# A change to a kernel

A Trainium2 kernel in raw Bass. Each change is traced through the code before it is run; then its result is given, and at the end why.

## The inputs

From the reference program:

~~~python
D_MODEL = 1024
BATCH = 1
SEQ = 256
DEPTH = 2
N_MIXERS = 2
SSM_GROUP = 16
SSM_GROUPS = D_MODEL // SSM_GROUP
SSM_STATE = 64
DT_MIN = 1e-3
DT_MAX = 1e-1
SSM_C_STD = 0.5
SB_HEADS = 16
SB_HEAD_DIM = D_MODEL // SB_HEADS
Q_BLOCK = 128
FFN_HIDDEN = -(-8 * D_MODEL // (3 * 256)) * 256
DEEPNORM_ALPHA = (2 * DEPTH) ** 0.25
DEEPNORM_BETA = (8 * DEPTH) ** -0.25
LN_EPS = 1e-5
N_SSM_LAYERS = (DEPTH + 1) // 2
N_SB_LAYERS = DEPTH // 2
ATT_HEADS = 8
ATT_KV_HEADS = 2
ATT_HEAD_DIM = 64
ATT_GROUP = ATT_HEADS // ATT_KV_HEADS
WINDOW = 128
ATT_BLOCK = 128
ROPE_DIM = ATT_HEAD_DIM // 4
ROPE_THETA = 500000.0
M_HEADS = 4
M_QK_DIM = 64
M_V_DIM = 128
M_CHUNK = 64
D_FF = 4 * D_MODEL
EPS = 1e-6
ATT_Q_W = ATT_HEADS * ATT_HEAD_DIM
ATT_KV_W = ATT_KV_HEADS * ATT_HEAD_DIM
M_QK_W = M_HEADS * M_QK_DIM
M_V_W = M_HEADS * M_V_DIM
IN_WIDTHS = (ATT_Q_W, ATT_KV_W, ATT_KV_W, M_QK_W, M_QK_W, M_V_W, M_V_W, 2 * M_HEADS, 2 * D_MODEL)
D_IN = sum(IN_WIDTHS)
def setup_inputs(seed=0):
    out = dict(first_inputs(seed))
    for name, value in second_inputs(seed + 1).items():
        if name != "x":
            out[name + "_2"] = value
    return out
def setup_inputs(seed=0):
    import zlib
    import numpy as np
    out = dict(_drawn_inputs(seed))
    spreads = {}
    factors = {'ssm_a_re': 8.0,
     'norm_mix_2': 2.983,
     'att_q_norm_2': 8.0,
     'att_k_norm_2': 8.0,
     'att_sinks_2': 5.766,
     'm_head_norm_2': 6.953}
    for name, (base, spread) in spreads.items():
        noise = np.random.default_rng([zlib.crc32(name.encode()), seed]).standard_normal(out[name].shape)
        drawn = base * np.exp(spread * noise) if base else spread * noise
        out[name] = __import__('jax').numpy.asarray(drawn.astype(out[name].dtype))
    for name, factor in factors.items():
        out[name] = (out[name] * factor).astype(out[name].dtype)
    return out
~~~

## The kernel

This version passes the check below. Parts that the changes do not touch are left out, as marked.

~~~python
from contextlib import ExitStack
import numpy as np
import concourse.bass as bass
from concourse import mybir
F32 = mybir.dt.float32
F32R = mybir.dt.float32r
I32 = mybir.dt.int32
ACT = mybir.ActivationFunctionType
ALU = mybir.AluOpType
AX = mybir.AxisListType.X
LN_EXP = "natural_log_exp_and_others"
P = 128
T = 256
D = 1024
KT = D // P
FFN = 2816
FF = 4096
ALPHA = 4.0 ** 0.25
LN_EPS, RMS_EPS = 1e-5, 1e-6
RING = 3
CH = 2048
HALF = CH // 2
SG, SH, SP, SL = 64, 16, 64, 8
SC = T // SL
SB_HEADS, HD = 16, 64
# ... lines 26 to 33 left out
CONST = {}
# ... lines 35 to 39 left out
def constants():
# ... lines 41 to 59 left out
    half = rd // 2
# ... lines 61 to 64 left out
    for b in (0, HD):
        for f in range(half):
            rot[b + half + f, b + f] = -1.0
            rot[b + f, b + half + f] = 1.0
        cos[b:b + half], cos[b + half:b + rd] = np.cos(ang), np.cos(ang)
        sin[b:b + half], sin[b + half:b + rd] = np.sin(ang), np.sin(ang)
# ... lines 71 to 83 left out
    put("sgn", sgn)
    return c
class Count:
    def __init__(self):
        self.n = 0
    def one(self):
        self.n += 1
# ... lines 91 to 100 stand in the diff
        return lambda i: [v[:, :, bass.ds(i * 256 + col, 256)]]
    def pair(m, gate):
        v = m.rearrange("(k p) (two n) -> two p k n", p=P, two=2)
        return lambda i: [v[1 - gate, :, :, bass.ds(i * P, P)], v[gate, :, :, bass.ds(i * P, P)]]
    def kt2(m):
        v = m.rearrange("(c k p) n -> p c k n", k=2, p=P)
        return lambda i: [v[:, bass.ds(i, 1), :, :]]
    def branch(a, m):
        va = a.rearrange("(k p) n -> p k n", p=P)
        vm = m.rearrange("(k p) n -> p k n", p=P)
        return lambda i: [(va, vm)[i % 2][:, :, 512 * (i // 2):512 * (i // 2) + 512]]
# ... lines 112 to 124 stand in the diff
               Gemm(f"o{l}", 2, "kt8", "sig_o", kt8(win, 1792), x=4 + 2 * l),
               Gemm(f"gates{l}", 8, "kt8", "sig_g", kt8(win, IN_QKVO + IN_IF), x=4 + 2 * l, layer=l),
# ... lines 127 to 133 stand in the diff
    for g in gs:
        g.c0, g.bank0 = c, bank
        g.gated0, g.act0, g.relu0, g.resid0 = cnt["gated"], cnt["act"], cnt["relu"], cnt["resid"]
        g.in_hid = prev_hid0 if prev else 0
        if g.evac in ("copy", "sig_o", "sig_g"):
            cnt["act"] += g.n
        elif g.evac == "gated":
            cnt["gated"] += g.n
        elif g.evac == "relu2":
            cnt["relu"] += g.n
        elif g.evac == "resid":
            cnt["resid"] += 4
        before = cnt["hid"]
# ... lines 147 to 153 stand in the diff
        if g.name.startswith("gates"):
            cnt["hid"] += 8
        prev_hid0, prev = before, g
        g.run0 = 0
        c += g.n
        if g.shape == "kt8":
            bank += g.n
# ... lines 161 to 164 left out
def stack(nc, w, out):
    gemms, n_chunks = plan(w)
    G = {g.name: g for g in gemms}
    ctx = ExitStack()
    with ctx:
# ... lines 170 to 174 left out
        for name, size in [("const", 4 * N_CONST), ("vec", 512), ("misc", 3072), ("raw", 4 * CH * RING),
                           ("wh", 4 * CH * RING), ("wl", 4 * CH * RING), ("res", 8192), ("xh", 8192), ("xl", 8192),
# ... lines 177 to 187 left out
        res = sb("res", [P, KT, T], "res")
        x_hi = sb("x_hi", [P, KT, T], "xh", 0, F32R)
        x_lo = sb("x_lo", [P, KT, T], "xl", 0, F32R)
        hid_hi = sb("hid_hi", [P, 32, T], "hh", 0, F32R)
        hid_lo = sb("hid_lo", [P, 32, T], "hl", 0, F32R)
        xn = sb("xn", [P, KT, T], "xc")
        sqr = sb("sqr", [P, 2, 512], "sq")
        gate_sb = sb("gate_sb", [P, RING, 512], "sg")
        prod = sb("prod", [P, 512], "zt")
        rstd = sb("rstd", [P, T], "rstd")
        vec_rows = sb("vec_rows", [108, P], "misc")
        vec = sb("vec", [P, 108], "vec")
        PS = ctx.enter_context(nc.psum_tensor("PS", [P, 8, 512], F32))
        acc = PS[:, 4:8, :]
        def C(name, rows=P):
            a, n = CONST[name]
            return const[0:rows, a:a + n]
        def column(kind, l, k):
            first = {"ln_mix_g": 0, "ln_mix_b": 16, "ln_ffn_g": 32, "ln_ffn_b": 48, "norm_mix": 64,
                     "norm_ffn": 80}
            if kind in first:
                c = first[kind] + 8 * l + k
            else:
                c = {"head": 96 + 4 * l + k, "q_norm": 104 + l, "k_norm": 106 + l}[kind]
            return vec[:, c:c + 1]
        ident = C("ident")
        a_count, v_count = Count(), Count()
        sems = {}
        def S(name):
            if name not in sems:
                sems[name] = ctx.enter_context(nc.semaphore(name))
            return sems[name]
        raw_ready = [S(f"raw_ready{s}") for s in range(RING)]
        act_step, dve_step = S("act_step"), S("dve_step")
        hi_done, lo_dve, lo_pool = S("hi_done"), S("lo_dve"), S("lo_pool")
        chunk_done = S("chunk_done")
        sig_done, z_done = S("sig_done"), S("z_done")
        act_done, relu_done, u_done = S("act_done"), S("relu_done"), S("u_done")
# ... lines 226 to 232 stand in the diff
            mid = max(n - head - tail, 0)
            turns = mid // RING
            if turns >= 2:
                with eng.Fori(0, turns) as t:
                    for k in range(RING):
                        body(t * RING + (head + k), (head + k) % RING, t + (head + k) // RING)
                start = head + turns * RING
            else:
                start = head
            for i in range(start, n):
                body(i, i % RING, i // RING)
        def load_chunk(eng, g, idx, k):
            j = g.c0 + idx
            s = (g.c0 + k) % RING
            if not isinstance(j, int) or j >= RING:
# ... lines 248 to 250 left out
            if g.shape == "kt2":
                src = srcs[0].rearrange("p c k n -> p (c k) n")
                parts = [src[:, 0:1, :], src[:, 1:2, :]]
                dst = raw[s][:, :].rearrange("p (k n) -> p k n", k=2)
                dsts = [dst[:, 0:1, :], dst[:, 1:2, :]]
            elif g.evac == "gated":
                parts = srcs
                dst = raw[s][:, :].rearrange("p (k m n) -> p m k n", k=8, m=2)
                dsts = [dst[:, 0], dst[:, 1]]
            else:
                kt = 8 if g.shape == "kt8" else 4
                parts = [srcs[0][:, 0:kt // 2, :], srcs[0][:, kt // 2:kt, :]]
                dst = raw[s][:, :].rearrange("p (k n) -> p k n", k=kt)
# ... lines 264 to 266 left out
        def split_hi(act, c, k, turn):
            s = (c + k) % RING
            act.wait_ge(raw_ready[s], turn * 32 + ((c + k) // RING + 1) * 32)
            nc.scalar.activation(w_hi[s][:, :], raw[s][:, :], ACT.Copy).then_inc(hi_done, 1)
        def split_lo(eng, c, idx, k, half, done):
# ... lines 272 to 275 left out
            e.tensor_tensor(w_lo[s][:, cols], raw[s][:, cols], w_hi[s][:, cols].bitcast(F32),
                              ALU.subtract).then_inc(done, 1)
        def base_of(g):
            return {"gated": (z_done, g.gated0), "relu2": (relu_done, g.relu0), "resid": (resid_done, g.resid0),
                    }.get(g.evac, (act_done, g.act0))
        def gemm_head(g):
            return 3 if base_of(g)[1] == 0 else 1
        def gemm_tensor(pe, g, only=None):
            drained, first = base_of(g)
            def three(dst, lhs_hi, lhs_lo, r_hi, r_lo, start, stop):
                nc.tensor.matmul(dst, lhs_hi, r_hi, start=start, stop=False, skip_group_check=True)
                nc.tensor.matmul(dst, lhs_hi, r_lo, start=False, stop=False, skip_group_check=True)
                return nc.tensor.matmul(dst, lhs_lo, r_hi, start=False, stop=stop, skip_group_check=True)
            def body(idx, k, turn):
                s = (g.c0 + k) % RING
                head = isinstance(idx, int)
                pe.wait_ge(lo_dve, idx + (g.c0 + 1))
                pe.wait_ge(lo_pool, idx + (g.c0 + 1))
                if g.shape == "kt8":
                    bank = (g.bank0 + k) % RING
                    if g.evac == "sig_g":
                        pe.wait_ge(drained, idx + first)
                    elif not head or idx + g.run0 >= RING:
# ... lines 299 to 333 stand in the diff
                    lo = w_lo[s][:, :].rearrange("p (k m n) -> p k m n", k=2, m=8)
                    for kt in range(2):
                        a = hid_hi[:, bass.ds(idx * 2 + kt, 1), :].rearrange("p a t -> p (a t)")
                        b = hid_lo[:, bass.ds(idx * 2 + kt, 1), :].rearrange("p a t -> p (a t)")
                        for m in range(8):
# ... lines 339 to 344 stand in the diff
                return
            chunk_loop(pe, g.n, gemm_head(g) if g.shape == "kt8" else (4 if g.shape == "kt4" else 1),
                       1 if g.shape == "kt2" else 0, body)
        def gemm_scalar(act, g):
            def body(idx, k, turn):
                bank = (g.bank0 + k) % RING
                act.wait_ge(chunk_done, idx + (g.c0 + 1))
                if g.evac == "gated":
                    nc.scalar.activation(gate_sb[:, k, 0:T], PS[:, bank, T:2 * T], g.func).then_inc(sig_done, 1)
                elif g.evac == "relu2":
                    if not isinstance(idx, int) or g.relu0 + idx >= RING:
                        act.wait_ge(u_done, idx + (g.relu0 - 2))
                    nc.scalar.activation(gate_sb[:, k, :], PS[:, bank, :], ACT.Relu).then_inc(relu_done, 1)
                elif g.evac == "copy":
                    nc.scalar.activation(proj(g, idx), PS[:, bank, :], ACT.Copy, scale=g.scale).then_inc(act_done, 1)
                elif g.evac == "sig_o":
                    nc.scalar.activation(sig_o[:, bass.ds(idx * 2, 2), :].rearrange("p a t -> p (a t)"),
                                         PS[:, bank, :], ACT.Sigmoid).then_inc(act_done, 1)
                if not isinstance(idx, int) or g.c0 + idx + RING < n_chunks:
                    split_hi(act, g.c0 + RING, k, turn)
            chunk_loop(act, g.n, 3 if g.evac == "relu2" and g.relu0 == 0 else 0,
                       RING if g.c0 + g.n == n_chunks else 0, body)
        def gates_drain(act, g, idx):
            act.wait_ge(chunk_done, g.c0 + idx + 1)
            nc.scalar.activation(sig_g[:, 2 * idx:2 * idx + 2, :].rearrange("p a t -> p (a t)"), PS[:, 0, :],
                                 ACT.Copy).then_inc(act_done, 1)
# ... lines 371 to 374 left out
        def gates_sigmoid(act, g):
            act.wait_ge(act_done, g.act0 + g.n)
            for t in (0, 8, 4, 12):
                v = sig_g[:, t:t + 4, :].rearrange("p a t -> p (a t)")
                nc.scalar.activation(v, v, ACT.Sigmoid).then_inc(sigg_done, 1)
        def gemm_vector(dve, g):
            def body(idx, k, turn):
                bank = (g.bank0 + k) % RING
                if g.evac == "gated":
                    n = idx + (g.gated0 + 1)
                    dve.wait_ge(sig_done, n)
                    if not isinstance(idx, int) or n > 1:
                        dve.wait_ge(hid_done, idx + g.hid0)
                    hi = hid_hi[:, bass.ds(idx, 1), :].rearrange("p a t -> p (a t)")
                    lo = hid_lo[:, bass.ds(idx, 1), :].rearrange("p a t -> p (a t)")
                    nc.vector.tensor_tensor(prod[:, 0:T], PS[:, bank, 0:T], gate_sb[:, k, 0:T],
                                            ALU.mult).then_inc(z_done, 1)
                    dve.wait_ge(z_done, n)
                    nc.vector.tensor_copy(hi, prod[:, 0:T]).then_inc(gated_hi, 1)
                    dve.wait_ge(gated_hi, n)
                    nc.vector.tensor_tensor(lo, prod[:, 0:T], hi.bitcast(F32), ALU.subtract).then_inc(hid_done, 1)
                elif g.evac == "relu2":
                    n = idx + (g.relu0 + 1)
                    dve.wait_ge(relu_done, n)
                    dve.wait_ge(hid_done, idx + g.hid0)
                    hi = hid_hi[:, bass.ds(idx * 2, 2), :].rearrange("p a t -> p (a t)")
                    lo = hid_lo[:, bass.ds(idx * 2, 2), :].rearrange("p a t -> p (a t)")
                    nc.vector.tensor_tensor(prod[:, :], gate_sb[:, k, :], gate_sb[:, k, :],
                                            ALU.mult).then_inc(u_done, 1)
                    dve.wait_ge(u_done, n)
                    nc.vector.tensor_copy(hi, prod[:, :]).then_inc(relu_hi, 1)
                    dve.wait_ge(relu_hi, n)
# ... lines 407 to 412 stand in the diff
                elif g.evac == "mix" and idx % 2 == 1:
                    mix_vector(dve, g, idx // 2)
                if not isinstance(idx, int) or g.c0 + idx + RING < n_chunks:
                    if g.shape == "kt2" and isinstance(idx, int) and idx == g.n - 1:
                        sum_resid(dve, g)
                    split_lo(dve, g.c0 + RING, idx, k, 0, lo_dve)
                elif g.shape == "kt2" and idx == g.n - 1:
                    sum_resid(dve, g)
# ... lines 421 to 460 stand in the diff
        LN_VEC = [("ln_mix_g", "ln_mix_b", 0), ("ln_ffn_g", "ln_ffn_b", 0), ("ln_mix_g", "ln_mix_b", 1),
                  ("ln_ffn_g", "ln_ffn_b", 1)]
        RMS_VEC = [("norm_mix", 0), ("norm_ffn", 0), ("norm_mix", 1), ("norm_ffn", 1)]
        def x_index(n):
            return n + 1 if n < 3 else n
        def res_wait(eng, n, q):
            if n < 4:
                eng.wait_ge(resid_done, 4 * n + q + 1)
            elif n == 4:
# ... lines 470 to 475 stand in the diff
                    if kt % 2 == 0:
                        res_wait(pe, n, kt // 2)
                    last = nc.tensor.matmul(PS[:, 3, 0:T], C("mean_d"), res[:, kt, :], start=kt == 0, stop=kt == KT - 1)
                last.then_inc(mean_ready, 1)
# ... lines 480 to 486 stand in the diff
                elif kt % 2:
                    last.then_inc(sq_used, 1)
        def norm_scalar(act, n):
            nc.scalar.preload_act_table_set(LN_EXP)
            src = xn if n < 4 else res
            for q in range(4):
                if n < 4:
                    act.wait_ge(centred, 4 * n + q + 1)
                else:
                    res_wait(act, n, q)
                if q >= 2:
                    act.wait_ge(sq_used, 3 * n + q - 1)
                nc.scalar.activation(sqr[:, q % 2, :], src[:, 2 * q:2 * q + 2, :].rearrange("p a t -> p (a t)"),
# ... lines 500 to 506 stand in the diff
            if n in (0, 2):
# ... lines 508 to 520 stand in the diff
                for q in range(4):
                    nc.vector.tensor_tensor(xn[:, 2 * q:2 * q + 2, :], res[:, 2 * q:2 * q + 2, :],
                                            PS[:, 3, 0:T].unsqueeze(1).to_broadcast([P, 2, T]),
                                            ALU.subtract).then_inc(centred, 1)
# ... lines 525 to 541 stand in the diff
        sb_soft = [sb(f"sb_soft{i}", [P, 2, 384], "sg" if i == 0 else "extra", 0) for i in range(2)]
        sb_nl = [sb(f"sb_nl{i}", [P, 2, 384], "extra", 3072 * (i + 1)) for i in range(2)]
        sb_w = [sb(f"sb_w{i}", [P, 2, 384], "sg" if i == 0 else "sq", 3072 if i == 0 else 0) for i in range(2)]
        vt_ready, vt_done, z_ready, nl_done = S("vt_ready"), S("vt_done"), S("z_ready"), S("nl_done")
        soft_done, cum_ready, w_done, o_ready = S("soft_done"), S("cum_ready"), S("w_done"), S("o_ready")
        sb_hi, sb_raw = S("sb_hi"), S("sb_raw")
        PAIRS = SB_HEADS // 2
        def z_banks(hp):
            return PS[:, 2 * (hp % 2):2 * (hp % 2) + 2, :]
        def sb_tensor(pe):
            pe.wait_ge(act_done, G["v"].act0 + G["v"].n)
            for half in range(2):
                for f in range(8):
                    last = nc.tensor.transpose(PS[:, 4 + 2 * half + f // 4, (f % 4) * P:(f % 4 + 1) * P],
                                               v_feat[:, f, half * P:(half + 1) * P], ident)
# ... lines 557 to 579 left out
            def outputs(hp):
# ... lines 581 to 583 left out
                if hp >= 2:
                    pe.wait_ge(hid_done, G["v"].hid0 + hp - 1)
# ... lines 586 to 601 left out
        def sb_scalar(act):
            nc.scalar.preload_act_table_set(LN_EXP)
            for i in range(4):
                act.wait_ge(vt_ready, i + 1)
                nc.scalar.activation(v_tok[:, i // 2, 512 * (i % 2):512 * (i % 2) + 512], PS[:, 4 + i, :],
                                     ACT.Copy).then_inc(vt_done, 1)
            for it in range(PAIRS + 1):
                if it < PAIRS:
# ... lines 610 to 613 left out
                    nc.scalar.activation(a[:, :, :], z_banks(it)[:, :, 0:384], ACT.Abs).then_inc(act_step, 1)
                    a_count.one()
                    act.wait_ge(act_step, a_count.n)
                    nc.scalar.activation(a[:, :, :], a[:, :, :], ACT.Exp, scale=-1.0).then_inc(act_step, 1)
                    a_count.one()
                    act.wait_ge(act_step, a_count.n)
                    nc.scalar.activation(a[:, :, :], a[:, :, :], ACT.Ln, bias=1.0).then_inc(soft_done, 1)
# ... lines 621 to 626 left out
        def sb_vector(dve):
            keep = C("sb_keep").unsqueeze(1).to_broadcast([P, 2, P])
            for it in range(PAIRS + 2):
                if it < PAIRS:
# ... lines 631 to 634 left out
                    nc.vector.scalar_tensor_tensor(out=nl[:, :, :], in0=z_banks(it)[:, :, 0:384], scalar=0.0,
                                                   in1=sb_soft[it % 2][:, :, :], op0=ALU.max, op1=ALU.add).then_inc(dve_step, 1)
# ... lines 637 to 642 left out
                if it >= 2:
# ... lines 644 to 646 left out
                    nc.vector.tensor_copy(hid_hi[:, hp, :], o).then_inc(sb_hi, 1)
                    dve.wait_ge(sb_hi, hp + 1)
                    nc.vector.tensor_tensor(hid_lo[:, hp, :], o, hid_hi[:, hp, :].bitcast(F32),
                                            ALU.subtract).then_inc(hid_done, 1)
# ... lines 651 to 746 left out
        def s5_tensor(pe):
# ... lines 748 to 774 left out
            pe.wait_ge(xt_done, KT)
# ... lines 776 to 855 left out
        def s5_scalar(act):
# ... lines 857 to 869 left out
            nc.scalar.activation(tab_c[0][:, :, :].rearrange("p g h -> p (g h)").rearrange("p (a b) -> p a b", a=2),
                                 PS[:, 4:6, :], ACT.Identity, scale=sgn[:, 1:2]).then_inc(tabs_done, 1)
            nc.scalar.activation(tab_c[1][:, :, :].rearrange("p g h -> p (g h)").rearrange("p (a b) -> p a b", a=2),
                                 PS[:, 6:8, :], ACT.Copy, scale=-1.0).then_inc(tabs_done, 1)
            act.wait_ge(ld_x, 16)
            for i in range(2):
                nc.scalar.activation(x_group[:, 32 * i:32 * i + 32, :].rearrange("c g (t h) -> c t g h", h=SH),
                                     x_chunk[:, :, 512 * i:512 * i + 512].rearrange("c t (g h) -> c t g h", h=SH),
                                     ACT.Copy).then_inc(grouped, 1)
            for f in range(KT):
                act.wait_ge(xt_ready, f // 2 * 2 + 2)
                nc.scalar.activation(res[:, f, :].rearrange("p (c t) -> p c t", t=SL), by_token(f), ACT.Copy).then_inc(xt_done, 1)
            for i in range(4):
                act.wait_ge(u_ready, i + 1)
                nc.scalar.activation(u_in[:, 16 * i:16 * i + 16, :].rearrange("p g c -> p (g c)"), PS[:, 4 + i, :],
                                     ACT.Copy).then_inc(u_done5, 1)
            act.wait_ge(vec_t, 1)
            nc.scalar.activation(vec[:, :], PS[:, 4, 0:108], ACT.Copy).then_inc(vec_done, 1)
            for b in range(NB):
                for q in range(4):
# ... lines 890 to 893 left out
                    nc.scalar.activation(s_in[:, 4 * q:4 * q + 4, :].rearrange("p g c -> p (g c)"), PS[:, 2 + n % 2, :],
                                         ACT.Copy).then_inc(e_done, 1)
                for q in range(4):
                    n = 4 * b + q
                    act.wait_ge(k_ready, n + 1)
                    nc.scalar.activation(kern[32 * b:32 * b + SH, 4 * q:4 * q + 4, :].rearrange("h g c -> h (g c)"),
                                         PS[0:SH, n % 2, :], ACT.Copy).then_inc(k_done, 1)
# ... lines 901 to 903 left out
            for b in range(2):
                for two in range(2):
                    for ri in range(2):
                        ins = nc.scalar.activation(dv[SP * two:SP * two + SP, ri, b], ds[SP * ri:SP * ri + SP, b, :, two, :],
                                                   ACT.Copy)
            ins.then_inc(din_act, 1)
# ... lines 910 to 912 left out
            nc.scalar.activation(st[0:SP, 0], rn[0:SP, 0], ACT.Copy).then_inc(st_act, 1)
            nc.scalar.activation(st[SP:P, 1], rn[SP:P, 1], ACT.Copy).then_inc(st_act, 1)
            def mixer_out(f):
# ... lines 916 to 921 left out
                nc.scalar.activation(x_hi[:, f, :], gelu[:, f, :], ACT.Copy).then_inc(xh_done, 1)
            for f in range(KT):
                act.wait_ge(y_ready, 2 * f + 1)
                nc.scalar.activation(*y_places(2 * f), ACT.Copy).then_inc(y_act, 1)
# ... lines 926 to 933 left out
        def y_places(q):
            src = y_bank(q).rearrange("c (g t h) -> c g t h", g=4, h=SH)
            dst = y_chunk[:, :, 4 * q * SH:4 * (q + 1) * SH].rearrange("c t (g h) -> c g t h", h=SH)
# ... lines 937 to 942 left out
        def s5_pool(pool):
# ... lines 944 to 951 left out
            for b in range(NB - 1):
# ... lines 953 to 959 left out
                Q.tensor_tensor(lag_b[b][:, :, :, :], lag_b[b][:, :, :, :], tmp_lag[:, :, :, :], ALU.add).then_inc(lag_step, 1)
        def s5_vector(dve):
# ... lines 962 to 976 left out
            V.tensor_scalar(kk, th, float(1 / (2 * np.pi)), magic, ALU.mult, ALU.add).then_inc(dve_step, 1)
            dve.wait_ge(dve_step, v_count.one())
            V.tensor_scalar(kk, kk, -magic, None, ALU.add).then_inc(dve_step, 1)
            dve.wait_ge(dve_step, v_count.one())
            V.scalar_tensor_tensor(out=r, in0=kk, scalar=-two_pi_hi, in1=th, op0=ALU.mult, op1=ALU.add).then_inc(dve_step, 1)
            dve.wait_ge(dve_step, v_count.one())
            V.scalar_tensor_tensor(out=r, in0=kk, scalar=-two_pi_lo, in1=r, op0=ALU.mult, op1=ALU.add).then_inc(dve_step, 1)
# ... lines 984 to 989 left out
            V.tensor_scalar(ca, ar, -1.0, float(np.pi / 2), ALU.mult, ALU.add).then_inc(arg_cos, 1)
# ... lines 991 to 999 left out
            nr, den, t0, t1, cr, ci = (tb[:, i, :] for i in (13, 14, 15, 16, 17, 18))
            cis = tb[:, 19, :]
            lb_im = pow_im[:, 1, :]
            V.tensor_scalar(nr, pow_re[:, 1, :], -1.0, None, ALU.add).then_inc(dve_step, 1)
# ... lines 1004 to 1006 left out
            V.tensor_tensor(t0, li, li, ALU.mult).then_inc(dve_step, 1)
            dve.wait_ge(dve_step, v_count.one())
            V.tensor_tensor(den, den, t0, ALU.add).then_inc(dve_step, 1)
# ... lines 1010 to 1012 left out
            V.tensor_tensor(t0, nr, lr, ALU.mult).then_inc(dve_step, 1)
# ... lines 1014 to 1016 left out
            V.tensor_tensor(t0, t0, t1, ALU.add).then_inc(dve_step, 1)
            dve.wait_ge(dve_step, v_count.one())
            V.tensor_tensor(cr, t0, den, ALU.mult).then_inc(dve_step, 1)
            dve.wait_ge(dve_step, v_count.one())
            V.tensor_tensor(t0, lb_im, lr, ALU.mult).then_inc(dve_step, 1)
# ... lines 1022 to 1024 left out
            V.tensor_tensor(t0, t0, t1, ALU.subtract).then_inc(dve_step, 1)
            dve.wait_ge(dve_step, v_count.one())
            V.tensor_tensor(ci, t0, den, ALU.mult).then_inc(dve_step, 1)
# ... lines 1028 to 1032 left out
            for lo, n in ((1, 1), (1, 2), (1, 4)):
                top = lo + n - 1
                src = slice(1, n + 1)
                dst = slice(top + 1, top + n + 1)
# ... lines 1037 to 1044 left out
                V.tensor_tensor(pow_re[:, dst, :], ta, tb2, ALU.subtract).then_inc(dve_step, 1)
# ... lines 1046 to 1050 left out
                V.tensor_tensor(pow_im[:, dst, :], ta, tb2, ALU.add).then_inc(dve_step, 1)
# ... lines 1052 to 1076 left out
            V.tensor_tensor(tab_b[0][:, :, :], tmp_b[0][:, :, :], tmp_b[1][:, :, :], ALU.add).then_inc(tabb_done, 1)
# ... lines 1078 to 1082 left out
            V.tensor_tensor(tab_b[1][:, :, :], tmp_b[0][:, :, :], tmp_b[1][:, :, :], ALU.subtract).then_inc(tabb_done, 1)
# ... lines 1084 to 1086 left out
            for b in range(NB):
# ... lines 1088 to 1096 left out
                V.tensor_tensor(so, so, tv, ALU.add).then_inc(sout_done, 1)
# ... lines 1098 to 1107 left out
            V.tensor_tensor(last_lag, last_lag, tv, ALU.add).then_inc(lag_last, 1)
# ... lines 1109 to 1112 left out
            for b in range(2, 4):
                for two in range(2):
                    for ri in range(2):
                        ins = V.tensor_copy(dv[SP * two:SP * two + SP, ri, b], ds[SP * ri:SP * ri + SP, b, :, two, :])
            ins.then_inc(din_dve, 1)
# ... lines 1118 to 1120 left out
            def advance(c):
# ... lines 1122 to 1124 left out
                V.tensor_tensor(scan_r[:, :, :], scan_q[:, :, 0, :], scan_q[:, :, 1, :], ALU.add).then_inc(scan_s, 1)
                dve.wait_ge(scan_s, c + 1)
                V.tensor_tensor(run[:, bass.ds(c + 1, 1), :, :].rearrange("p a r g -> p (a r) g"), scan_r[:, :, :],
                                d_in[:, bass.ds(c, 1), :, :].rearrange("p a r g -> p (a r) g"),
                                ALU.add).then_inc(scan_n, 1)
# ... lines 1130 to 1145 left out
            for f in range(KT):
                dve.wait_ge(xh_done, f + 1)
                V.tensor_tensor(x_lo[:, f, :], gelu[:, f, :], x_hi[:, f, :].bitcast(F32), ALU.subtract).then_inc(xl_done, 1)
# ... lines 1149 to 1196 left out
        def hyb_tensor(pe, l):
            g = G[f"gates{l}"]
            hid0 = g.hid0
            MMr = dict(skip_group_check=True)
            pe.wait_ge(act_done, g.act0)
# ... lines 1202 to 1262 left out
            def outputs(p):
                pe.wait_ge(pt_done, AP_ * l + p + 1)
                if p >= 1:
                    pe.wait_ge(hid_done, hid0 + p)
# ... lines 1267 to 1334 left out
        def hyb_scalar(act, l):
            g = G[f"gates{l}"]
            nc.scalar.preload_act_table_set(LN_EXP)
            act.wait_ge(act_done, g.act0)
            if l == 0:
                act.wait_ge(vec_done, 1)
                for i in range(2):
                    nc.scalar.activation(q_gain[:, i:i + 1], column("q_norm", i, 0), ACT.Copy,
                                         scale=HD ** -0.5).then_inc(gain_done, 1)
            nc.scalar.activation(qk_buf[:, :, :], ztile[:, 0:5, :], ACT.Square).then_inc(qsq_done, 1)
            act.wait_ge(gi_done, l + 1)
            nc.scalar.activation(nlf_t[:, :, :], gate_if[:, :, MH:2 * MH], ACT.Abs).then_inc(act_step, 1)
            a_count.one()
            act.wait_ge(act_step, a_count.n)
            nc.scalar.activation(nlf_t[:, :, :], nlf_t[:, :, :], ACT.Exp, scale=-1.0).then_inc(act_step, 1)
            a_count.one()
            act.wait_ge(act_step, a_count.n)
            nc.scalar.activation(nlf_t[:, :, :], nlf_t[:, :, :], ACT.Ln, bias=1.0).then_inc(soft_f, 1)
            act.wait_ge(vtm_ready, l + 1)
            nc.scalar.activation(va_tok[:, :, :].rearrange("p t d -> p (t d)"), PS[:, 1, 0:T], ACT.Copy).then_inc(va_done, 1)
            for t in range(2):
                nc.scalar.activation(vm_tok[:, t, :], PS[:, 2 + t, :], ACT.Copy).then_inc(va_done, 1)
            eps = const[:, CONST["sgn"][0] + 3:CONST["sgn"][0] + 4]
            act.wait_ge(qss_ready, l + 1)
            flat = qk_buf[:, :, :].rearrange("p a t -> p (a t)")
            nc.scalar.activation(flat[:, 0:1024].rearrange("p (a b) -> p a b", a=2), PS[:, 4:6, :], ACT.Ln, bias=eps).then_inc(act_step, 1)
            a_count.one()
            nc.scalar.activation(flat[:, 1024:1280], PS[:, 6, 0:T], ACT.Ln, bias=eps).then_inc(act_step, 1)
            a_count.one()
            act.wait_ge(act_step, a_count.n)
            nc.scalar.activation(flat, flat, ACT.Exp, scale=-0.5).then_inc(qrs_done, 1)
# ... lines 1366 to 1368 left out
            for it in range(AP_ + 1):
                if it < AP_:
                    n = AP_ * l + it
                    act.wait_ge(mx_done, n + 1)
                    for hd in range(2):
                        for blk in range(2):
                            cols = slice(0, P) if blk == 0 else slice(P, 384)
                            nc.scalar.activation(a_prob[it % 2][:, hd, cols], PS[:, 4 + 2 * (it % 2) + hd, cols], ACT.Exp,
                                                 bias=neg_m[:, it, hd, blk:blk + 1],
# ... lines 1378 to 1381 left out
                if it >= 1:
# ... lines 1383 to 1386 left out
                    nc.scalar.activation(a_probT[:, :, :], PS[:, 2:4, 0:384], ACT.Copy).then_inc(pt_done, 1)
                if 1 <= it < AP_:
                    gates_hi(act, g, it + 1)
            def bounds(h):
# ... lines 1391 to 1396 left out
                nc.scalar.activation(m_exp[h % 2][:, 0:T], d[:, 0:T], ACT.Exp, bias=a_col[:, 0, h:h + 1]).then_inc(x_done, 1)
                nc.scalar.activation(m_exp[h % 2][:, T:384], d[:, T:384], ACT.Exp, bias=a_col[:, 1, h:h + 1]).then_inc(x_done, 1)
# ... lines 1399 to 1402 left out
            for h in range(MH):
# ... lines 1404 to 1413 left out
                if h >= 1:
                    act.wait_ge(hid_done, g.hid0 + 4 + h)
                nc.scalar.activation(m_rs[:, :], PS[:, 1, 0:T], ACT.Ln, bias=eps).then_inc(act_step, 1)
                a_count.one()
                act.wait_ge(act_step, a_count.n)
                nc.scalar.activation(m_rs[:, :], m_rs[:, :], ACT.Exp, scale=-0.5).then_inc(hrs_done, 1)
# ... lines 1420 to 1422 left out
        def hyb_vector(dve, l):
# ... lines 1424 to 1428 left out
            V.tensor_tensor(gate_if[:, :, :], PS[:, 7, 0:2 * IN_IF].rearrange("p (t f) -> p t f", t=2),
                            gate_bias[:, IN_IF * l:IN_IF * l + IN_IF].unsqueeze(1).to_broadcast([P, 2, IN_IF]),
                            ALU.add).then_inc(gi_done, 1)
# ... lines 1432 to 1435 left out
            V.tensor_tensor(nlf[:, :, :], nlf[:, :, :], nlf_t[:, :, :], ALU.add).then_inc(nlf_done, 1)
# ... lines 1437 to 1444 left out
            V.tensor_tensor(qk_rot[:, :, :], ztile[:, 0:5, :], C("cos").unsqueeze(1).to_broadcast([P, 5, T]), ALU.mult).then_inc(dve_step, 1)
# ... lines 1446 to 1452 left out
            V.tensor_tensor(qk_buf[:, 4, :], PS[:, 6, 0:T], C("sin"), ALU.mult).then_inc(dve_step, 1)
            dve.wait_ge(dve_step, v_count.one())
            V.tensor_tensor(qk_rot[:, :, :], qk_rot[:, :, :], qk_buf[:, :, :], ALU.add).then_inc(dve_step, 1)
# ... lines 1456 to 1475 left out
            def normalise(p):
# ... lines 1477 to 1483 left out
                for hd in range(2):
                    for blk in range(2):
                        pr = a_prob[p % 2][:, hd, 0:P] if blk == 0 else a_prob[p % 2][:, hd, P:384]
                        ins = V.tensor_scalar(pr, pr, p_inv[:, p, hd, blk:blk + 1], None, ALU.mult)
# ... lines 1488 to 1545 left out
                V.scalar_tensor_tensor(out=m_out[:, :], in0=hm_raw[:, h % 2, :], scalar=column("head", l, h),
                                       in1=m_rs[:, :], op0=ALU.mult, op1=ALU.mult).then_inc(dve_step, 1)
# ... lines 1548 to 1665 left out
~~~

## The check

Each version is built for the chip and then run in the instruction-level simulator with its race detector on. The run must end, and the outputs must be finite and agree with the reference within bounds. A version can fail by a data race, a semaphore race, a deadlock, NaN or inf, wrong values, a read of memory that it has not written, or a refusal by the build. The simulator fills memory that was never written with NaN and refuses most reads of bytes that still belong to an earlier tile.

## Change 1, to the kernel above

~~~diff
--- before.py
+++ after.py
@@ -91,10 +91,11 @@
         return self.n
 class Gemm:
     def __init__(self, name, n, shape, evac, src, x=None, func=None, alpha=None, per=None, scale=None, layer=None,
-                 half=False):
+                 half=False, normed=0, order=0):
         self.name, self.n, self.shape, self.evac, self.src = name, n, shape, evac, src
         self.x, self.func, self.alpha, self.per = x, func, alpha, per
         self.scale, self.layer, self.half = scale, layer, half
+        self.normed, self.order = normed, order
 def plan(w):
     def kt8(m, col=0):
         v = m.rearrange("(k p) n -> p k n", p=P)
@@ -112,13 +113,13 @@
     gs = [Gemm("glu", 8, "kt8", "gated", pair(w["ssm_w_glu"][0], 1), x=0, func=ACT.Sigmoid),
           Gemm("ssm_out", 4, "kt8", "resid", kt8(w["ssm_w_out"][0]), alpha=ALPHA),
           Gemm("gu0", 22, "kt8", "gated", pair(w["ffn_w_gu"][0], 0), x=1, func=ACT.Silu),
-          Gemm("down0", 11, "kt2", "resid", kt2(w["ffn_w_down"][0]), alpha=ALPHA, per=1),
+          Gemm("down0", 11, "kt2", "resid", kt2(w["ffn_w_down"][0]), alpha=ALPHA, per=1, normed=KT),
           Gemm("q", 4, "kt8", "copy", kt8(w["sb_w_qkv"][0]), x=2, scale=HD ** -0.5),
           Gemm("k", 4, "kt8", "copy", kt8(w["sb_w_qkv"][0], D), x=2, scale=1.0),
           Gemm("v", 4, "kt8", "copy", kt8(w["sb_w_qkv"][0], 2 * D), x=2, scale=1.0),
-          Gemm("sb_out", 4, "kt8", "resid", kt8(w["sb_w_o"][0]), alpha=ALPHA),
+          Gemm("sb_out", 4, "kt8", "resid", kt8(w["sb_w_o"][0]), alpha=ALPHA, normed=2 * KT),
           Gemm("gu1", 22, "kt8", "gated", pair(w["ffn_w_gu"][1], 0), x=3, func=ACT.Silu),
-          Gemm("down1", 11, "kt2", "resid", kt2(w["ffn_w_down"][1]), alpha=ALPHA, per=1)]
+          Gemm("down1", 11, "kt2", "resid", kt2(w["ffn_w_down"][1]), alpha=ALPHA, per=1, normed=3 * KT, order=1)]
     for l in range(2):
         win = w["w_in_2"][l]
         gs += [Gemm(f"in{l}", 7, "kt8", "copy", kt8(win), x=4 + 2 * l, scale=1.0),
@@ -127,7 +128,7 @@
                Gemm(f"mix{l}", 4, "kt4", "mix", branch(w["w_att_branch_2"][l], w["w_m_branch_2"][l]), layer=l),
                Gemm(f"out{l}", 4, "kt8", "resid", kt8(w["w_out_2"][l]), alpha=1.0, half=True),
                Gemm(f"ff1_{l}", 16, "kt8", "relu2", kt8(w["w_ff1_2"][l]), x=5 + 2 * l),
-               Gemm(f"ff2_{l}", 16, "kt2", "resid", kt2(w["w_ff2_2"][l]), alpha=1.0, per=2)]
+               Gemm(f"ff2_{l}", 16, "kt2", "resid", kt2(w["w_ff2_2"][l]), alpha=1.0, per=2, order=2 + l)]
     c = bank = 0
     cnt = {"gated": 0, "act": 0, "relu": 0, "resid": 0, "hid": 0, "seq": 0}
     prev = None
@@ -147,7 +148,7 @@
         if g.evac in ("gated", "relu2"):
             cnt["hid"] += g.n
         elif g.evac == "mix":
-            cnt["hid"] += 2
+            cnt["hid"] += 4
         g.hid0 = before
         if g.name == "v":
             cnt["hid"] += 8
@@ -226,7 +227,7 @@
         resid_done, mix_done = S("resid_done"), S("mix_done")
         gated_hi, relu_hi, hid_done = S("gated_hi"), S("relu_hi"), S("hid_done")
         xh_done, xl_done = S("xh_done"), S("xl_done")
-        sigg_done = S("sigg_done")
+        sigg_done, mix_ready, acc_done = S("sigg_done"), S("mix_ready"), S("acc_done")
         def chunk_loop(eng, n, head, tail, body):
             for i in range(min(head, n)):
                 body(i, i % RING, i // RING)
@@ -299,35 +300,42 @@
                         pe.wait_ge(drained, idx + (first - 2))
                     if g.evac == "sig_g":
                         bank = 0
+                    elif g.half:
+                        bank += 4
                     hi = w_hi[s][:, :].rearrange("p (k m n) -> p k m n", k=8, m=2)
                     lo = w_lo[s][:, :].rearrange("p (k m n) -> p k m n", k=8, m=2)
-                    for m in range(2):
-                        for kt in range(KT):
-                            if head and idx == 0 and m == 0:
-                                if g.x is not None:
-                                    pe.wait_ge(xl_done, KT * g.x + kt + 1)
-                                else:
-                                    pe.wait_ge(hid_done, g.in_hid + (kt // 4 if g.half else kt) + 1)
+                    first_chunk = head and idx == 0
+                    order = [(kt, m) for kt in range(KT) for m in range(2)] if first_chunk else [
+                        (kt, m) for m in range(2) for kt in range(KT)]
+                    for kt, m in order:
+                        if first_chunk and m == 0:
                             if g.x is not None:
-                                a, b = x_hi[:, kt, :], x_lo[:, kt, :]
+                                pe.wait_ge(xl_done, KT * g.x + kt + 1)
                             else:
-                                t0 = 8 if g.half else 0
-                                a, b = hid_hi[:, t0 + kt, :], hid_lo[:, t0 + kt, :]
-                            last = three(PS[:, bank, m * T:(m + 1) * T], hi[:, kt, m, :], lo[:, kt, m, :], a, b,
-                                         kt == 0, kt == KT - 1)
+                                pe.wait_ge(hid_done, g.in_hid + (kt // 2 if g.half else kt) + 1)
+                        if g.x is not None:
+                            a, b = x_hi[:, kt, :], x_lo[:, kt, :]
+                        else:
+                            t0 = 8 if g.half else 0
+                            a, b = hid_hi[:, t0 + kt, :], hid_lo[:, t0 + kt, :]
+                        last = three(PS[:, bank, m * T:(m + 1) * T], hi[:, kt, m, :], lo[:, kt, m, :], a, b,
+                                     kt == 0 and m == 0, kt == KT - 1)
                 elif g.shape == "kt4":
                     which, half = idx % 2, idx // 2
-                    if half:
-                        pe.wait_ge(mix_done, 4 * g.layer + 2)
+                    if half and which == 0:
+                        pe.wait_ge(hid_done, g.in_hid + 8)
+                        pe.wait_ge(act_done, G[f"gates{g.layer}"].act0 + G[f"gates{g.layer}"].n)
                     hi = w_hi[s][:, :].rearrange("p (k m n) -> p k m n", k=4, m=4)
                     lo = w_lo[s][:, :].rearrange("p (k m n) -> p k m n", k=4, m=4)
                     for m in range(4):
                         for kt in range(4):
                             if m == 0 and half == 0:
                                 pe.wait_ge(hid_done, g.in_hid + 4 * which + kt + 1)
-                            dst = acc[:, 2 * which + m // 2, (m % 2) * T:(m % 2 + 1) * T]
+                            dst = PS[:, mix_bank(half, which, m // 2), (m % 2) * T:(m % 2 + 1) * T]
                             last = three(dst, hi[:, kt, m, :], lo[:, kt, m, :], hid_hi[:, 4 * which + kt, :],
-                                         hid_lo[:, 4 * which + kt, :], kt == 0, kt == 3)
+                                         hid_lo[:, 4 * which + kt, :], kt == 0 and m % 2 == 0, kt == 3)
+                        if which == 1 and m == 1:
+                            last.then_inc(mix_ready, 1)
                 else:
                     pe.wait_ge(hid_done, idx * 2 + (g.in_hid + 2) if g.per == 1 else idx + (g.in_hid + 1))
                     hi = w_hi[s][:, :].rearrange("p (k m n) -> p k m n", k=2, m=8)
@@ -339,6 +347,8 @@
                             last = three(acc[:, m // 2, (m % 2) * T:(m % 2 + 1) * T], hi[:, kt, m, :], lo[:, kt, m, :],
                                          a, b, head and idx == 0 and kt == 0 and m % 2 == 0,
                                          head and idx == g.n - 1 and kt == 1)
+                            if head and idx == g.n - 1 and kt == 1 and m in (1, 3, 5):
+                                last.then_inc(acc_done, 1)
                 last.then_inc(chunk_done, 1)
             if only is not None:
                 body(only, only % RING, only // RING)
@@ -407,6 +417,10 @@
                     nc.vector.tensor_tensor(lo, prod[:, :], hi.bitcast(F32), ALU.subtract).then_inc(hid_done, 1)
                 elif g.evac == "resid" and g.shape == "kt8":
                     dve.wait_ge(chunk_done, idx + (g.c0 + 1))
+                    if isinstance(idx, int) and idx == 0 and g.normed:
+                        dve.wait_ge(res_normed, g.normed)
+                    if g.half:
+                        bank += 4
                     r = res[:, bass.ds(idx * 2, 2), :].rearrange("p a t -> p (a t)")
                     nc.vector.scalar_tensor_tensor(out=r, in0=r, scalar=g.alpha, in1=PS[:, bank, :], op0=ALU.mult,
                                                    op1=ALU.add).then_inc(resid_done, 1)
@@ -421,40 +435,41 @@
             chunk_loop(dve, g.n, 4 if g.shape == "kt4" else 0,
                        RING if g.c0 + g.n == n_chunks else (1 if g.shape == "kt2" else 0), body)
         def sum_resid(dve, g):
-            dve.wait_ge(chunk_done, g.c0 + g.n)
+            if g.normed:
+                dve.wait_ge(res_normed, g.normed)
             for q in range(4):
+                if q < 3:
+                    dve.wait_ge(acc_done, 3 * g.order + q + 1)
+                else:
+                    dve.wait_ge(chunk_done, g.c0 + g.n)
                 r = res[:, 2 * q:2 * q + 2, :].rearrange("p a t -> p (a t)")
                 nc.vector.scalar_tensor_tensor(out=r, in0=r, scalar=g.alpha, in1=acc[:, q, :], op0=ALU.mult,
                                                op1=ALU.add).then_inc(resid_done, 1)
+        def mix_bank(half, which, q):
+            return (4 if half == 0 else 0) + 2 * which + q
         def mix_vector(dve, g, half):
             dve.wait_ge(sigg_done, 4 * g.layer + 2 * half + 2)
-            dve.wait_ge(chunk_done, g.c0 + 2 * half + 2)
             for q in range(2):
+                if q == 0:
+                    dve.wait_ge(mix_ready, 2 * g.layer + half + 1)
+                else:
+                    dve.wait_ge(chunk_done, g.c0 + 2 * half + 2)
                 if half or q:
-                    dve.wait_ge(dve_step, v_count.n)
+                    dve.wait_ge(hid_done, g.hid0 + 2 * half + q)
                 t = 4 * half + 2 * q
                 ga = sig_g[:, t:t + 2, :].rearrange("p a t -> p (a t)")
                 gm = sig_g[:, 8 + t:10 + t, :].rearrange("p a t -> p (a t)")
                 hi = hid_hi[:, 8 + t:10 + t, :].rearrange("p a t -> p (a t)")
                 lo = hid_lo[:, 8 + t:10 + t, :].rearrange("p a t -> p (a t)")
-                nc.vector.tensor_tensor(prod[:, :], acc[:, q, :], ga, ALU.mult).then_inc(dve_step, 1)
+                nc.vector.tensor_tensor(prod[:, :], PS[:, mix_bank(half, 0, q), :], ga, ALU.mult).then_inc(dve_step, 1)
                 v_count.one()
-                nc.vector.tensor_tensor(gate_sb[:, 0, :], acc[:, 2 + q, :], gm, ALU.mult).then_inc(dve_step, 1)
-                v_count.one()
-                dve.wait_ge(dve_step, v_count.n)
-                ins = nc.vector.tensor_tensor(prod[:, :], prod[:, :], gate_sb[:, 0, :], ALU.add)
-                ins.then_inc(mix_done, 1)
+                nc.vector.tensor_tensor(gate_sb[:, 0, :], PS[:, mix_bank(half, 1, q), :], gm, ALU.mult).then_inc(dve_step, 1)
+                dve.wait_ge(dve_step, v_count.one())
+                nc.vector.tensor_tensor(prod[:, :], prod[:, :], gate_sb[:, 0, :], ALU.add).then_inc(mix_done, 1)
                 dve.wait_ge(mix_done, 4 * g.layer + 2 * half + q + 1)
                 nc.vector.tensor_copy(hi, prod[:, :]).then_inc(dve_step, 1)
-                v_count.one()
-                dve.wait_ge(dve_step, v_count.n)
-                ins = nc.vector.tensor_tensor(lo, prod[:, :], hi.bitcast(F32), ALU.subtract)
-                if q == 0:
-                    ins.then_inc(dve_step, 1)
-                    v_count.one()
-                else:
-                    ins.then_inc(hid_done, 1)
-                    dve.wait_ge(hid_done, g.hid0 + half + 1)
+                dve.wait_ge(dve_step, v_count.one())
+                nc.vector.tensor_tensor(lo, prod[:, :], hi.bitcast(F32), ALU.subtract).then_inc(hid_done, 1)
         mean_ready, var_ready, rstd_done = S("mean_ready"), S("var_ready"), S("rstd_done")
         centred, sq_done, sq_used = S("centred"), S("sq_done"), S("sq_used")
         scaled, res_normed = S("scaled"), S("res_normed")
@@ -470,6 +485,8 @@
                 eng.wait_ge(res_normed, 8 * 3 + 2 * q + 2)
             else:
                 eng.wait_ge(resid_done, 4 * (n - 1) + q + 1)
+        def var_bank(n):
+            return 4 if n < 4 else 3
         def norm_tensor(pe, n):
             if n < 4:
                 for kt in range(KT):
@@ -480,7 +497,7 @@
             for kt in range(KT):
                 if kt % 2 == 0:
                     pe.wait_ge(sq_done, 4 * n + kt // 2 + 1)
-                last = nc.tensor.matmul(PS[:, 4, 0:T], C("mean_d"), sqr[:, kt // 2 % 2, (kt % 2) * T:(kt % 2 + 1) * T],
+                last = nc.tensor.matmul(PS[:, var_bank(n), 0:T], C("mean_d"), sqr[:, kt // 2 % 2, (kt % 2) * T:(kt % 2 + 1) * T],
                                         start=kt == 0, stop=kt == KT - 1)
                 if kt == KT - 1:
                     last.then_inc(var_ready, 1)
@@ -500,7 +517,7 @@
                                      ACT.Square).then_inc(sq_done, 1)
             act.wait_ge(var_ready, n + 1)
             eps = const[:, CONST["sgn"][0] + (2 if n < 4 else 3):][:, 0:1]
-            nc.scalar.activation(rstd[:, :], PS[:, 4, 0:T], ACT.Ln, bias=eps).then_inc(act_step, 1)
+            nc.scalar.activation(rstd[:, :], PS[:, var_bank(n), 0:T], ACT.Ln, bias=eps).then_inc(act_step, 1)
             a_count.one()
             act.wait_ge(act_step, a_count.n)
             nc.scalar.activation(rstd[:, :], rstd[:, :], ACT.Exp, scale=-0.5).then_inc(rstd_done, 1)
@@ -508,13 +525,16 @@
                 nc.scalar.preload_act_table(ACT.Silu)
             for kt in range(KT):
                 act.wait_ge(scaled, KT * n + kt + 1)
-                if n < 4:
+                if n < 3:
+                    nc.scalar.activation(x_hi[:, kt, :], xn[:, kt, :], ACT.Identity, bias=ln_bias(n, kt)).then_inc(xh_done, 1)
+                elif n > 3:
+                    nc.scalar.activation(x_hi[:, kt, :], xn[:, kt, :], ACT.Copy).then_inc(xh_done, 1)
+            if n < 4:
+                for kt in range(KT):
                     nc.scalar.activation(res[:, kt, :], xn[:, kt, :], ACT.Identity,
-                                         bias=column(LN_VEC[n][1], LN_VEC[n][2], kt)).then_inc(res_normed, 1)
-                    if n == 3:
-                        continue
-                    act.wait_ge(res_normed, KT * n + kt + 1)
-                nc.scalar.activation(x_hi[:, kt, :], (res if n < 4 else xn)[:, kt, :], ACT.Copy).then_inc(xh_done, 1)
+                                         bias=ln_bias(n, kt)).then_inc(res_normed, 1)
+        def ln_bias(n, kt):
+            return column(LN_VEC[n][1], LN_VEC[n][2], kt)
         def norm_vector(dve, n):
             if n < 4:
                 dve.wait_ge(mean_ready, n + 1)
@@ -525,17 +545,25 @@
             dve.wait_ge(rstd_done, n + 1)
             if n < 4:
                 dve.wait_ge(centred, 4 * n + 4)
-            for kt in range(KT):
+            def scale(kt):
                 gain = column(LN_VEC[n][0], LN_VEC[n][2], kt) if n < 4 else column(RMS_VEC[n - 4][0], RMS_VEC[n - 4][1], kt)
                 nc.vector.scalar_tensor_tensor(out=xn[:, kt, :], in0=(xn if n < 4 else res)[:, kt, :], scalar=gain,
                                                in1=rstd[:, :], op0=ALU.mult, op1=ALU.mult).then_inc(scaled, 1)
-            if n == 3:
-                return
-            for kt in range(KT):
-                m = KT * x_index(n) + kt + 1
-                dve.wait_ge(xh_done, m)
-                nc.vector.tensor_tensor(x_lo[:, kt, :], (res if n < 4 else xn)[:, kt, :], x_hi[:, kt, :].bitcast(F32),
-                                        ALU.subtract).then_inc(xl_done, 1)
+            def split(kt):
+                dve.wait_ge(scaled, KT * n + kt + 1)
+                dve.wait_ge(xh_done, KT * x_index(n) + kt + 1)
+                hi = x_hi[:, kt, :].bitcast(F32)
+                if n < 4:
+                    nc.vector.scalar_tensor_tensor(out=x_lo[:, kt, :], in0=xn[:, kt, :], scalar=ln_bias(n, kt), in1=hi,
+                                                   op0=ALU.add, op1=ALU.subtract).then_inc(xl_done, 1)
+                else:
+                    nc.vector.tensor_tensor(x_lo[:, kt, :], xn[:, kt, :], hi, ALU.subtract).then_inc(xl_done, 1)
+            ahead = 3
+            for kt in range(KT + ahead):
+                if kt < KT:
+                    scale(kt)
+                if kt >= ahead and n != 3:
+                    split(kt - ahead)
         qkv = sb("qkv", [P, 16, T], "hh", 16 * 4 * T)
         v_feat = sb("v_feat", [P, 8, T], "hl", 16 * 4 * T)
         v_tok = sb("v_tok", [P, 2, D], "hl", 24 * 4 * T)
~~~

### Trace

1. Hunks in order.
 - `Gemm`: new fields `normed`, `order`.
 - `plan`: `normed` = 8, 16, 24 on down0, sb_out, down1; `order` = 0, 1, 2, 3 over the four kt2 products; mix adds 4 to the `hid` count instead of 2.
 - New semaphores `mix_ready`, `acc_done`.
 - kt8 matmuls: banks +4 for `half`, kt-outer order on the first chunk, one `start` per bank.
 - kt4: banks 4..7 for half 0 and 0..3 for half 1, new waits, `mix_ready`.
 - kt2: `acc_done` on m = 1, 3, 5.
 - DVE resid: `res_normed` wait and bank +4; `sum_resid` waits per bank.
 - `mix_vector`: waits and `hid_done` per q.
 - Norm: variance bank 3 for n ≥ 4; `x_hi` straight from `xn`, `res` written last; scale and split interleaved, 3 apart.

2. Does one `start` per bank still sum correctly? On the first chunk, kt=0 m=0 starts and clears the written bits of the 2 KiB bank. The three products then write columns 0..255. kt=0 m=1 has start False on columns 256..511, whose bits are clear, so its first matmul overwrites and the next two add. The PSUM page of the Trainium skill states that rule: clear bit overwrites, set bit adds. On later chunks m=0 finishes all kt first, and m=1 again meets clear bits. The kt4 form, `kt == 0 and m % 2 == 0`, behaves the same in each bank.

3. First-chunk waits: `if first_chunk and m == 0` comes before both m at that kt, so each operand tile is awaited once before use. idx 0 is always a Python int, since `gemm_head` is at least 1.

4. Is the first chunk's bank free when m=1 now writes early? For ssm_out, glu leaves bank0 = 8, so bank 2, last used by glu idx 5. PE waits for `lo_dve` of chunk c0+1, issued in DVE body glu idx 5 after that body's multiply, `z_done` wait and `gated_hi` wait. The multiply itself followed `sig_done`, so ACT's read is finished too. Both halves of the bank are drained.

5. `acc_done`: the kt2 loop is kt outer, m inner. At idx n-1, kt=1, bank q is complete at m=2q+1, giving three increments; m=7 carries `chunk_done`. down0 waits for 1, 2, 3; down1 for 4, 5, 6; ff2_0 for 7, 8, 9; ff2_1 for 10, 11, 12. DVE reads bank 4 while PE writes 5 or higher, so there is no collision. The TensorE page says matmuls complete in program order, so the increment covers earlier ones.

6. Mix semaphores. `mix_ready` rises once per half, at which=1, m=1: two per layer, and the wait is 2·layer+half+1. For half 0, q=0 reads banks 4 and 6, both complete, while PE may be writing 7. q=1 waits for `chunk_done` c0+2, after m=3. For half 1, q=0 reads 0 and 2, q=1 reads 1 and 3.

7. Can half 1 overwrite banks 0..3 while hybrid readers remain? idx 2 waits for `hid_done` in_hid+8, where in_hid is the gates' hid0, so all eight mixer outputs exist. Reads such as ACT's `PS[:, 1, 0:T]` feed those outputs. Bank 0 is also read by `gates_drain`; `act_done` ≥ act0+n closes that one. ACT issues those `gates_drain` reads before any mix work, and they wait for `chunk_done` of the gates chunks, which PE issues before mix, so this wait adds no new cycle.

8. Out uses 4 + (bank0+k)%3, that is banks 4..6. Its first matmul may begin after one mix `hid_done`, when only q=0 (banks 4, 6) is known read. Is bank 5 still being read for q=1? Out chunk 0 needs `lo_dve` c0+1. That split belongs to chunk mix.c0+4, issued in DVE body mix idx 1, after `mix_vector(…, 0)`. There both q multiplies are awaited through `dve_step` before the split is issued. Banks 4..7 are drained. Half 1 sits in 0..3, which out never writes. Out idx 3 reuses out idx 0's bank and waits for `resid_done` resid0+1. DVE adds the same 4.

9. `hid_done` counts: mix increments once per (half, q), four in all. Out waits for in_hid + kt//2 + 1, in_hid being mix's hid0; kt 0,1 use tiles 8,9 (q=0, half 0) and kt 6,7 use 14,15, the fourth. ff1's hid0 becomes mix's hid0+4, so its first `prod` write waits for the last mix subtract. Within mix, q and half transitions wait for hid0+1, +2, +3: each previous `lo` read of `prod` is finished.

10. `dve_step`: the first multiply counts one, the second is counted in `v_count.one()` with the wait, and the copy likewise. Three increments, three counts; the former extra on `lo` is removed from both sides. `prod` after the add is guarded by `mix_done` 4·layer+2·half+q+1, and `gate_sb` reuse by the same wait.

11. Variance bank 3 for n ≥ 4. n=4: bank 3 last held norm 3's mean, read by DVE before `centred`, and squares follow. n=5, 7: mix half 1's bank 3 was read before mix's fourth `hid_done`, which out needed. n=6: relu2 uses banks 0..2. ACT's Ln reads the same `var_bank(n)`. Bank 4 would have met out's reads; bank 3 does not.

12. Delayed `res` write: could the residual use old `res`? down0 waits for 8 (norm 0), sb_out 16 (norms 0, 1), down1 24. DVE loops for kt8 resid have n=4, turns=1, so idx stays an int and the idx==0 wait is emitted. out0 follows norm 4, whose squares wait up to 8·3+8 = 32, and DVE reaches `res` only after `rstd_done`. `xn` is rewritten at the next norm only after those same waits, so ACT's late reads of it are done. Whether other buffers share region "xc" lies in omitted lines.

13. Split arithmetic: `x_hi` rounds xn+bias; `x_lo` = (xn+bias) − x_hi in one VectorE operation, all inputs SBUF fp32 with a [P,1] scalar. `split` waits for `scaled` 8n+kt+1 and `xh_done` 8·x_index+kt+1. With ahead=3, `scale(3)` precedes `split(0)`, and the last trips are splits 5, 6, 7. ACT needs only `scaled`, so no cycle exists. At n=3, eight scales run and no split, while ACT adds eight to `res_normed`, reaching 32.

14. Does the earlier DVE start endanger a weight slot? `split_hi` still follows ACT's `chunk_done` wait. `split_lo` reads `w_hi`; its own waits are in omitted lines 272 to 275, which the diff leaves alone. For kt2, the final `chunk_done` wait is still taken at q=3. In `mix_vector` it moves to q=1, still ahead of the split.

15. No fault was found. The riskiest new access is out's first chunk in banks 4..6 beside mix half 0's reads, closed by `pe.wait_ge(lo_dve, idx + (g.c0 + 1))` together with DVE's order and its `dve_step` wait. The remaining risk is aliasing in omitted lines. The forecast is a pass.

Verdict before the run: it passes the check (chance of passing: 85 in 100).

### Result

The version passed the check.

## Why change 1 passed

A near version failed with a data race:

~~~text
PsumBankConflict: PSUM bank conflict (core 0): PE WRITE(PS) and the earlier DVE READ(PS) both use PSUM bank 4, partitions 0-31, and nothing orders them: the earlier instruction is DVE instruction #768 and engine PE is only synchronized with DVE instructions through #767.
[cut]
~~~

From that version to this one:

~~~diff
--- before.py
+++ after.py
@@ -486,4 +486,6 @@
             else:
                 eng.wait_ge(resid_done, 4 * (n - 1) + q + 1)
+        def var_bank(n):
+            return 4 if n < 4 else 3
         def norm_tensor(pe, n):
             if n < 4:
@@ -496,5 +498,5 @@
                 if kt % 2 == 0:
                     pe.wait_ge(sq_done, 4 * n + kt // 2 + 1)
-                last = nc.tensor.matmul(PS[:, 4, 0:T], C("mean_d"), sqr[:, kt // 2 % 2, (kt % 2) * T:(kt % 2 + 1) * T],
+                last = nc.tensor.matmul(PS[:, var_bank(n), 0:T], C("mean_d"), sqr[:, kt // 2 % 2, (kt % 2) * T:(kt % 2 + 1) * T],
                                         start=kt == 0, stop=kt == KT - 1)
                 if kt == KT - 1:
@@ -516,5 +518,5 @@
             act.wait_ge(var_ready, n + 1)
             eps = const[:, CONST["sgn"][0] + (2 if n < 4 else 3):][:, 0:1]
-            nc.scalar.activation(rstd[:, :], PS[:, 4, 0:T], ACT.Ln, bias=eps).then_inc(act_step, 1)
+            nc.scalar.activation(rstd[:, :], PS[:, var_bank(n), 0:T], ACT.Ln, bias=eps).then_inc(act_step, 1)
             a_count.one()
             act.wait_ge(act_step, a_count.n)
~~~

The fragile place is the variance matmul after `out{l}`. `out{l}` now accumulates in banks 4 to 6 (`bank += 4`), and DVE reads them chunk by chunk. For n = 5, `norm_tensor` waits only for `sq_done` 4n+1 before its first matmul. That square needs just the first residual add, so later adds may still be reading.

Counting kt8 chunks gives `out0` bank0 = 89, so idx 0 to 3 use banks 6, 4, 5, 6. The add at idx 1 reads bank 4. For `out1`, bank0 = 126, and idx 3 reads bank 4.

The near version wrote the variance to `PS[:, 4, 0:T]`. Its message gives a PE write against a DVE read of bank 4, one DVE instruction past what PE had synchronized with. The pair is likely the n = 5 variance and the idx 1 add.

`return 4 if n < 4 else 3` moves both the write and the Ln read. Mix half 1 was the last to use bank 3 before n = 5 and 7. Its reads precede the fourth mix `hid_done`, which out's first chunk awaits.

The rule comes from the message and the skill's PSUM page: different engines' accesses to one bank × quadrant must be ordered, whatever the columns.

On a chip. No chip run of this version is shown, and a pass in the simulator leaves that open.

The trace in hindsight. The forecast was right. Step 11 decided it: "Bank 4 would have met out's reads; bank 3 does not". It names the near version's fault, though without showing that the first variance matmul waits for one residual add only. Step 15 ranked another access as riskiest, out's first chunk beside mix half 0. Its closure holds too: out chunk 0 is mix.c0+4, split in DVE body idx 1 after `mix_vector`. Step 12 left the "xc" region and step 14 the split's own waits to omitted lines; the passing run settles both doubts for the checker.

To carry over. When a product's PSUM banks are moved, list every other writer of the new banks, including the small norm matmuls that start after only the first residual add, and check each against the last read of that bank, not the first.
